# Where the normalised GLA outputs live between the apply step and the delayed store

A Trainium2 kernel in Tile, reviewed for correctness before it was run.

## The reference

~~~python
import jax, jax.numpy as jnp
from jax import lax
import numpy as np
D_MODEL = 1024
BATCH = 1
SEQ = 1024
DEPTH = 1
GRID_W = 64
CTX_LEN = 256
NA_HEADS = 8
NA_HEAD_DIM = 64
NA_WIN_ROWS = 8
NA_WIN_COLS = 16
GLA_HEADS = 4
GLA_DK = 64
GLA_DV = 128
GLA_GATE_RANK = 16
GLA_GATE_TAU = 16.0
GLA_LOG_ALPHA_MIN = -1.0
GLA_CHUNK = 64
ROPE_THETA = 10000.0
D_FF = ((8 * D_MODEL + 3 * 256 - 1) // (3 * 256)) * 256
N_MOD = 6
NORM_EPS = 1e-6
NEG_INF = -1e30
NA_WIDTH = NA_HEADS * NA_HEAD_DIM
GLA_QK_WIDTH = GLA_HEADS * GLA_DK
GLA_V_WIDTH = GLA_HEADS * GLA_DV
IN_SPLITS = (NA_WIDTH, NA_WIDTH, NA_WIDTH, GLA_QK_WIDTH, GLA_QK_WIDTH, GLA_V_WIDTH, GLA_V_WIDTH,
             2 * GLA_GATE_RANK, D_MODEL, D_MODEL)
IN_OFFSETS = tuple(int(o) for o in np.cumsum(IN_SPLITS)[:-1])
D_IN = sum(IN_SPLITS)
kernel_name = "hybrid_na_gla_diffusion_block"
def rmsnorm(x, g):
    xf = x.astype(jnp.float32)
    y = xf * lax.rsqrt(jnp.mean(xf * xf, axis=-1, keepdims=True) + NORM_EPS)
    return (y * g.astype(jnp.float32)).astype(x.dtype)
def modulate(h, shift, scale):
    return h * (1 + scale) + shift
def heads(t, n):
    return t.reshape(*t.shape[:-1], n, -1)
def flip(t):
    return jnp.flip(t, axis=1)
def axial_rope(x, row_pos, col_pos):
    half = x.shape[-1] // 2
    n = half // 2
    freqs = ROPE_THETA ** (-jnp.arange(n, dtype=jnp.float32) / n)
    def rotate(xa, pos):
        ang = pos.astype(jnp.float32)[:, None] * freqs
        cos = jnp.cos(ang)[None, :, None, :]
        sin = jnp.sin(ang)[None, :, None, :]
        x1 = xa[..., :n].astype(jnp.float32)
        x2 = xa[..., n:].astype(jnp.float32)
        return jnp.concatenate([x1 * cos - x2 * sin, x1 * sin + x2 * cos], axis=-1)
    out = jnp.concatenate([rotate(x[..., :half], row_pos), rotate(x[..., half:], col_pos)], axis=-1)
    return out.astype(x.dtype)
def log_decay(z_lr, w_alpha, b_alpha):
    B, L, _ = z_lr.shape
    z = jnp.einsum('bldr,drk->bldk', z_lr.reshape(B, L, 2, GLA_GATE_RANK), w_alpha) + b_alpha
    la = jnp.maximum(jax.nn.log_sigmoid(z.astype(jnp.float32)) / GLA_GATE_TAU, GLA_LOG_ALPHA_MIN)
    la = la.reshape(B, L, 2, GLA_HEADS, GLA_DK)
    return la[:, :, 0], la[:, :, 1]
def gla_chunked(q, k, v, log_a, s0):
    B, L, H, dk = q.shape
    dv = v.shape[-1]
    n = L // GLA_CHUNK
    f32 = jnp.float32
    qc = q.astype(f32).reshape(B, n, GLA_CHUNK, H, dk)
    kc = k.astype(f32).reshape(B, n, GLA_CHUNK, H, dk)
    vc = v.astype(f32).reshape(B, n, GLA_CHUNK, H, dv)
    b = jnp.cumsum(log_a.astype(f32).reshape(B, n, GLA_CHUNK, H, dk), axis=2)
    b_last = b[:, :, -1:]
    q_dec = qc * jnp.exp(b)
    k_inv = kc * jnp.exp(-b)
    k_end = kc * jnp.exp(b_last - b)
    incl = jnp.tril(jnp.ones((GLA_CHUNK, GLA_CHUNK), dtype=bool))
    att = jnp.where(incl, jnp.einsum('bnihd,bnjhd->bnhij', q_dec, k_inv), 0.0)
    o_intra = jnp.einsum('bnhij,bnjhv->bnihv', att, vc)
    u = jnp.einsum('bnjhd,bnjhv->bnhdv', k_end, vc)
    decay = jnp.exp(b_last[:, :, 0])
    def step(s, inp):
        d_n, u_n = inp
        return d_n[..., None] * s + u_n, s
    _, s_prev = lax.scan(step, s0.astype(f32), (jnp.moveaxis(decay, 1, 0), jnp.moveaxis(u, 1, 0)))
    o_inter = jnp.einsum('bnihd,nbhdv->bnihv', q_dec, s_prev)
    return (o_intra + o_inter).reshape(B, L, H, dv)
def gla_final_state(k, v, log_a):
    b = jnp.cumsum(log_a.astype(jnp.float32), axis=1)
    w = jnp.exp(b[:, -1:] - b)
    return jnp.einsum('blhd,blhv->bhdv', k.astype(jnp.float32) * w, v.astype(jnp.float32))
def gla_bidir(q, k, v, la_f, la_b, s0_f, s0_b):
    o_f = gla_chunked(q, k, v, la_f, s0_f)
    o_b = flip(gla_chunked(flip(q), flip(k), flip(v), flip(la_b), s0_b))
    return o_f + o_b
def neighborhood_attention(q, k, v, k_ctx, v_ctx, rpb):
    B, L, H, Dh = q.shape
    rows = L // GRID_W
    kh = min(NA_WIN_ROWS, rows)
    kw = NA_WIN_COLS
    r = jnp.arange(rows)
    row_start = jnp.clip(r - kh // 2, 0, rows - kh)
    key_rows = row_start[:, None] + jnp.arange(kh)[None, :]
    cidx = jnp.arange(GRID_W)
    col_start = jnp.clip(cidx - kw // 2, 0, GRID_W - kw)
    in_win = (cidx[None, :] >= col_start[:, None]) & (cidx[None, :] < col_start[:, None] + kw)
    mask = jnp.broadcast_to(in_win[:, None, :], (GRID_W, kh, GRID_W)).reshape(GRID_W, kh * GRID_W)
    dr = key_rows - r[:, None]
    dc = jnp.clip(cidx[None, :] - cidx[:, None], -(kw - 1), kw - 1)
    bias = rpb.astype(jnp.float32)[:, dr[:, None, :, None] + NA_WIN_ROWS - 1,
                                   dc[None, :, None, :] + kw - 1]
    bias = bias.reshape(H, rows, GRID_W, kh * GRID_W)
    qg = q.reshape(B, rows, GRID_W, H, Dh)
    kb = k.reshape(B, rows, GRID_W, H, Dh)[:, key_rows].reshape(B, rows, kh * GRID_W, H, Dh)
    vb = v.reshape(B, rows, GRID_W, H, Dh)[:, key_rows].reshape(B, rows, kh * GRID_W, H, Dh)
    scale = NA_HEAD_DIM ** -0.5
    s_loc = jnp.einsum('brqhd,brkhd->bhrqk', qg, kb).astype(jnp.float32) * scale + bias
    s_loc = jnp.where(mask, s_loc, NEG_INF)
    s_ctx = jnp.einsum('brqhd,bkhd->bhrqk', qg, k_ctx).astype(jnp.float32) * scale
    p = jax.nn.softmax(jnp.concatenate([s_loc, s_ctx], axis=-1), axis=-1).astype(v.dtype)
    n_loc = kh * GRID_W
    o = (jnp.einsum('bhrqk,brkhd->brqhd', p[..., :n_loc], vb)
         + jnp.einsum('bhrqk,bkhd->brqhd', p[..., n_loc:], v_ctx))
    return o.reshape(B, L, H * Dh)
def context_attention(q, k, v):
    s = jnp.einsum('bqhd,bkhd->bhqk', q, k).astype(jnp.float32) * NA_HEAD_DIM ** -0.5
    p = jax.nn.softmax(s, axis=-1).astype(v.dtype)
    o = jnp.einsum('bhqk,bkhd->bqhd', p, v)
    return o.reshape(*o.shape[:2], -1)
def merge_branches(o_na, o_gla, og, m_a, m_b, gla_norm_g, w_br_na, w_br_gla, w_o):
    o_gla = rmsnorm(o_gla, gla_norm_g)
    o_gla = o_gla.reshape(*o_gla.shape[:2], -1).astype(og.dtype) * jax.nn.silu(og)
    y = jax.nn.sigmoid(m_a) * (o_na @ w_br_na) + jax.nn.sigmoid(m_b) * (o_gla @ w_br_gla)
    return y @ w_o
def swiglu(h, w_gate, w_up, w_down):
    return (jax.nn.silu(h @ w_gate) * (h @ w_up)) @ w_down
def setup_inputs(seed: int = 0) -> dict:
    key = jax.random.key(seed)
    ks = jax.random.split(key, 21)
    def nrm(k, shape, s):
        return jax.random.normal(k, shape, jnp.float32) * s
    L = DEPTH
    return {
        "x": nrm(ks[0], (BATCH, SEQ, D_MODEL), 1.0),
        "c": nrm(ks[1], (BATCH, D_MODEL), 1.0),
        "ctx": nrm(ks[2], (BATCH, CTX_LEN, D_MODEL), 1.0),
        "c_ctx": nrm(ks[3], (D_MODEL,), 1.0),
        "w_mod": nrm(ks[4], (L, D_MODEL, N_MOD * D_MODEL), 0.5 * D_MODEL ** -0.5),
        "b_mod": nrm(ks[5], (L, N_MOD * D_MODEL), 0.02),
        "norm1_g": 1.0 + nrm(ks[6], (L, D_MODEL), 0.05),
        "norm2_g": 1.0 + nrm(ks[7], (L, D_MODEL), 0.05),
        "w_in": nrm(ks[8], (L, D_MODEL, D_IN), D_MODEL ** -0.5),
        "na_q_norm_g": 1.0 + nrm(ks[9], (L, NA_HEAD_DIM), 0.05),
        "na_k_norm_g": 1.0 + nrm(ks[10], (L, NA_HEAD_DIM), 0.05),
        "na_rpb": nrm(ks[11], (L, NA_HEADS, 2 * NA_WIN_ROWS - 1, 2 * NA_WIN_COLS - 1), 0.5),
        "gla_w_alpha": nrm(ks[12], (L, 2, GLA_GATE_RANK, GLA_QK_WIDTH), GLA_GATE_RANK ** -0.5),
        "gla_b_alpha": 1.0 + nrm(ks[13], (L, 2, GLA_QK_WIDTH), 0.5),
        "gla_norm_g": 1.0 + nrm(ks[14], (L, GLA_DV), 0.05),
        "w_branch_na": nrm(ks[15], (L, NA_WIDTH, D_MODEL), NA_WIDTH ** -0.5),
        "w_branch_gla": nrm(ks[16], (L, GLA_V_WIDTH, D_MODEL), GLA_V_WIDTH ** -0.5),
        "w_out": nrm(ks[17], (L, D_MODEL, D_MODEL), D_MODEL ** -0.5),
        "w_ffn_gate": nrm(ks[18], (L, D_MODEL, D_FF), D_MODEL ** -0.5),
        "w_ffn_up": nrm(ks[19], (L, D_MODEL, D_FF), D_MODEL ** -0.5),
        "w_ffn_down": nrm(ks[20], (L, D_FF, D_MODEL), D_FF ** -0.5),
    }
def reference(x, c, ctx, c_ctx, w_mod, b_mod, norm1_g, norm2_g, w_in, na_q_norm_g, na_k_norm_g, na_rpb,
              gla_w_alpha, gla_b_alpha, gla_norm_g, w_branch_na, w_branch_gla, w_out,
              w_ffn_gate, w_ffn_up, w_ffn_down):
    B, L, _ = x.shape
    t = jnp.arange(L)
    row_pos, col_pos = t // GRID_W, t % GRID_W
    for layer in range(DEPTH):
        mod = jax.nn.silu(c) @ w_mod[layer] + b_mod[layer]
        mod_c = jax.nn.silu(c_ctx) @ w_mod[layer] + b_mod[layer]
        sh1, sc1, g1, sh2, sc2, g2 = jnp.split(mod[:, None, :], N_MOD, axis=-1)
        sh1c, sc1c, g1c, sh2c, sc2c, g2c = jnp.split(mod_c, N_MOD, axis=-1)
        (wq_na, wk_na, wv_na, wq_g, wk_g, wv_g, w_og, w_lr, w_ma, w_mb) = jnp.split(w_in[layer], IN_OFFSETS, axis=1)
        h = modulate(rmsnorm(x, norm1_g[layer]), sh1, sc1)
        hc = modulate(rmsnorm(ctx, norm1_g[layer]), sh1c, sc1c)
        k_na_c = rmsnorm(heads(hc @ wk_na, NA_HEADS), na_k_norm_g[layer])
        v_na_c = heads(hc @ wv_na, NA_HEADS)
        k_g_c = heads(hc @ wk_g, GLA_HEADS)
        v_g_c = heads(hc @ wv_g, GLA_HEADS)
        la_f_c, la_b_c = log_decay(hc @ w_lr, gla_w_alpha[layer], gla_b_alpha[layer])
        s_ctx_f = gla_final_state(k_g_c, v_g_c, la_f_c)
        s_ctx_b = gla_final_state(flip(k_g_c), flip(v_g_c), flip(la_b_c))
        (q_na, k_na, v_na, q_g, k_g, v_g, og, z_lr, m_a, m_b) = jnp.split(h @ w_in[layer], IN_OFFSETS, axis=-1)
        q_na = rmsnorm(heads(q_na, NA_HEADS), na_q_norm_g[layer])
        k_na = rmsnorm(heads(k_na, NA_HEADS), na_k_norm_g[layer])
        o_na = neighborhood_attention(q_na, k_na, heads(v_na, NA_HEADS), k_na_c, v_na_c, na_rpb[layer])
        q_g = axial_rope(heads(q_g, GLA_HEADS), row_pos, col_pos) * GLA_DK ** -0.5
        k_g = axial_rope(heads(k_g, GLA_HEADS), row_pos, col_pos)
        la_f, la_b = log_decay(z_lr, gla_w_alpha[layer], gla_b_alpha[layer])
        o_g = gla_bidir(q_g, k_g, heads(v_g, GLA_HEADS), la_f, la_b, s_ctx_f, s_ctx_b)
        mix = merge_branches(o_na, o_g, og, m_a, m_b, gla_norm_g[layer],
                             w_branch_na[layer], w_branch_gla[layer], w_out[layer])
        if layer + 1 < DEPTH:
            q_na_c = rmsnorm(heads(hc @ wq_na, NA_HEADS), na_q_norm_g[layer])
            o_na_c = context_attention(q_na_c, k_na_c, v_na_c)
            s_zero = jnp.zeros((B, GLA_HEADS, GLA_DK, GLA_DV), jnp.float32)
            q_g_c = heads(hc @ wq_g, GLA_HEADS) * GLA_DK ** -0.5
            o_g_c = gla_bidir(q_g_c, k_g_c, v_g_c, la_f_c, la_b_c, s_zero, s_zero)
            mix_c = merge_branches(o_na_c, o_g_c, hc @ w_og, hc @ w_ma, hc @ w_mb, gla_norm_g[layer],
                                   w_branch_na[layer], w_branch_gla[layer], w_out[layer])
            ctx = ctx + g1c * mix_c
            hc2 = modulate(rmsnorm(ctx, norm2_g[layer]), sh2c, sc2c)
            ctx = ctx + g2c * swiglu(hc2, w_ffn_gate[layer], w_ffn_up[layer], w_ffn_down[layer])
        x = x + g1 * mix
        h2 = modulate(rmsnorm(x, norm2_g[layer]), sh2, sc2)
        x = x + g2 * swiglu(h2, w_ffn_gate[layer], w_ffn_up[layer], w_ffn_down[layer])
    return x
_drawn_inputs = setup_inputs
def setup_inputs(seed=0):
    import zlib
    import numpy as np
    out = dict(_drawn_inputs(seed))
    spreads = {}
    factors = {'ctx': 3.096,
     'b_mod': 2.77,
     'norm1_g': 5.008,
     'norm2_g': 3.565,
     'na_q_norm_g': 8.0,
     'na_k_norm_g': 8.0,
     'na_rpb': 8.0,
     'gla_norm_g': 8.0}
    for name, (base, spread) in spreads.items():
        noise = np.random.default_rng([zlib.crc32(name.encode()), seed]).standard_normal(out[name].shape)
        drawn = base * np.exp(spread * noise) if base else spread * noise
        out[name] = __import__('jax').numpy.asarray(drawn.astype(out[name].dtype))
    for name, factor in factors.items():
        out[name] = (out[name] * factor).astype(out[name].dtype)
    return out
~~~

## The kernel before

This version deadlocked:

~~~text
DeadlockException: Deadlock detected!
Tile on_6439 (needed by I-6440, InstTensorTensor from kernel.py::847) is waiting for a slot of tag 'st' of pool 'stg' (bufs=3); all of that tag's slots are held by on_6375, on_6377, on_6437.
Tile ogt_6595 (needed by I-6596, InstDMACopy from kernel.py::854) is waiting for a slot of tag 'sb' of pool 'stg' (bufs=3); all of that tag's slots are held by ogt_6540, ogt_6549, ogt_6586.
Tile raw_7168 (needed by I-7169, InstDMACopy from kernel.py::193) is waiting for a slot of tag 'raw' (without tag= or offset=, a tile's tag is its name) of pool 'rawp' (bufs=3); all of that tag's slots are held by X_6448, X_6450, raw_7162.
Tile w_hi_7164 (needed by I-7166, InstTensorCopy from kernel.py::185) is waiting for a slot of tag 'w' of pool 'wp' (bufs=8); all of that tag's slots are held by w_hi_6471, w_hi_6477, w_hi_6862, w_hi_6868, w_lo_6472, w_lo_6478, w_lo_6863, w_lo_6869.
Tile psd_6536 (needed by I-6537, InstMatmult from kernel.py::127) is waiting for a slot of tag 'mm' of pool 'mm' (bufs=2); all of that tag's slots are held by psd_6313, psd_6481.
If the tiles on a line above must be live at the same time, raise bufs= for their tag or give some of them another tag.
  line 1359, in kernel: with _tile.TileContext(nc) as tc:
~~~

Parts that the change does not touch are left out, as marked.

~~~python
from contextlib import ExitStack, nullcontext
import numpy as np
import concourse.bass as bass
import concourse.tile as tile
from concourse import mybir
from concourse.masks import make_identity
from concourse._compat import with_exitstack
F32 = mybir.dt.float32
F32R = mybir.dt.float32r
AF = mybir.ActivationFunctionType
ALU = mybir.AluOpType
AX = mybir.AxisListType
PSUM = bass.MemoryType.PSUM
DRAM = bass.MemoryType.DRAM
P = 128
D = 1024
T = 1024
TC = 256
KT = D // P
NT = T // P
NTC = TC // P
ROWS = 16
GW = 64
NAH = 8
GH = 4
DFF = 2816
NG = DFF // 256
EPS = 1e-6
HD = 2
NGV = 2
NPRE = 4
HP = 400
BO = 1
HQ = 0
TPI = 2
HT = 0
FE = 1
NE = 1
PO = 0
NWM = 3
NJ = 5
NWX = 1
FC = ((), (), (), (0, 1), (2, 3), (4,), (5, 6), (7,), ())
XL = ((4, 5), (6, 7), (8,), (9,), (), (), (), (), ())
F1 = ((), (), (0, 1), (2, 3), (4,), (5,), (6,), (7,), ())
NS = 2
SQ_ACT = False
OORD = (0, 0, 1, 1)
FIN = 2
SAX = 0
F6 = 0
NPB = 3
NAO = False
ORD = "f2 t0 l t1 w f1 a0 t2 f1 a1 f1 a2 p".split()
FG = 0
FSTART = 8
PREP = (2, 2, 2, 0)
NPH = 2
NPREP = 1
NORM_ACT = 1
NF = lambda i: i and i % 3 == 0
GATE = (None,) * 10
BIG = 1e30
NX2 = 8
NEARLY = 3
SWQ = 0
NWE = 2
LPOOL = 0
EE = [None] * 11
NTAIL = 2
CX = 1
ZH = 4
MID = 6
FK = 1
FQ = 1
FE_ = 1
FU = 1
# ... lines 78 to 84 left out
AP_ = 0
# ... lines 86 to 117 left out
):
    nc = tc.nc
    ACT, DVE, POOL, SP = nc.scalar, nc.vector, nc.gpsimd, nc.sync
    sched = mybir.DependencyInfo(mybir.DependencyClass.NoSync, mybir.DependencyReason.SCHED_ONLY)
    order = {"on": False, "last": None}
    class Ordered:
        def __getattr__(self, name):
            op = getattr(nc.tensor, name)
            def issue(*args, **kw):
                r = op(*args, **kw)
                if order["on"]:
                    if order["last"] is not None:
                        tc.add_manual_dep(r.ins, order["last"].ins.name, sched, reason="order")
# ... lines 131 to 133 left out
    PE = Ordered()
    def in_order(on):
        order.update(on=on, last=None)
    dram = ctx.enter_context(tc.tile_pool(name="dram", bufs=1, space=DRAM))
    q_d = dram.tile([T, D], F32, name="q_d")
    k_d = dram.tile([T, D], F32, name="k_d")
    v_d = dram.tile([T, 512], F32, name="v_d")
    kc_d = dram.tile([TC, D], F32, name="kc_d")
    vc_d = dram.tile([TC, 512], F32, name="vc_d")
    gqk_d = dram.tile([T, 512], F32, name="gqk_d")
    gv_d = dram.tile([T, 512], F32, name="gv_d")
    gkc_d = dram.tile([TC, 256], F32, name="gkc_d")
    ein_d = dram.tile([4 * P, T + TC], F32, name="ein_d")
    ex_d = dram.tile([4 * P, T], F32, name="ex_d")
    gvc_d = dram.tile([TC, 512], F32, name="gvc_d")
    og_d = dram.tile([512, T], F32, name="og_d")
    ma_d = dram.tile([D, T], F32, name="ma_d")
    mb_d = dram.tile([D, T], F32, name="mb_d")
    ona_d = dram.tile([512, T], F32, name="ona_d")
    ogl_d = dram.tile([512, T], F32, name="ogl_d")
    x2_d = dram.tile([T, D], F32, name="x2_d")
    z_d = dram.tile([32, T + TC], F32, name="z_d")
    mod_d = dram.tile([4, D], F32, name="mod_d")
    s_d = dram.tile([7 * NG * P, 512], F32, name="s_d")
    def pool(name, bufs=1, side="left", space=None):
        kw = {"space": space} if space is not None else {}
        return tc.tile_pool(name=name, bufs=bufs, side=side, reuse_waits="tile", **kw)
    const = ctx.enter_context(tc.tile_pool(name="const", bufs=1))
    rawp = ctx.enter_context(tc.tile_pool(name="rawp", bufs=3))
    small = ctx.enter_context(tc.tile_pool(name="small", bufs=4))
    stg = ctx.enter_context(tc.tile_pool(name="stg", bufs=3))
    def page(name, dt=F32, cols=512, tag="st"):
        return stg.tile([P, cols], dt, tag=tag, name=name)
    ident = const.tile([P, P], F32, name="ident")
    make_identity(nc, ident)
    edge = ctx.enter_context(pool("edge", side="right"))
    ones = edge.tile([P, 2], F32, name="ones")
    DVE.memset(ones, 1.0)
    nhalf = edge.tile([P, 16], F32, name="nhalf")
    DVE.memset(nhalf, -0.5)
    cs_in = const.tile([P, KT, 2], F32, name="cs_in")
    SP.dma_start(cs_in, cT)
    sel_sb = const.tile([P, 2], F32, name="sel_sb")
    n1_sb = const.tile([P, KT], F32, name="n1_sb")
    n2_sb = const.tile([P, KT], F32, name="n2_sb")
    bcol = const.tile([P, 32], F32, name="bcol")[:, 0:16]
    qg_sb = const.tile([P, 1], F32, name="qg_sb")
    kg_sb = const.tile([P, 1], F32, name="kg_sb")
    qgn = const.tile([P, 1], F32, name="qgn")
    marks = {}
    def hi_lo(hi, lo, src, lo_eng=None, after=None, part=None):
        c = ACT.copy(hi, src)
        if after is not None:
            tc.add_manual_dep(c.ins, marks[after].ins.name, sched, reason="order")
# ... lines 188 to 190 left out
    def load_page(pl, src, k0, per, ncols, tag, scale_row=None, lo_eng=None, after=None, bufs=8):
        raw = rawp.tile([P, per, ncols], F32, tag="raw", name="raw")
# ... lines 193 to 195 left out
        hi = pl.tile([P, per, ncols], F32R, tag=tag, name="w_hi", bufs=bufs)
        lo = pl.tile([P, per, ncols], F32R, tag=tag, name="w_lo", bufs=bufs)
# ... lines 198 to 213 left out
    def rms_scale(ss, n):
        w = ss.shape[1]
        r = small.tile([P, w], F32, tag=f"r{w}", name="r")
# ... lines 217 to 222 left out
    hh = hp.tile([P, KT, T], F32R, name="hh")
    hl = hp.tile([P, KT, T], F32R, name="hl")
    with ExitStack() as sa:
        hcp = sa.enter_context(pool("hcp"))
        ones_r = hcp.tile([P, P], F32R, name="ones_r")
        ACT.copy(ones_r, ones[:, 0:1].broadcast_to([P, P]))
        cs = hcp.tile([P, KT, 32], F32, name="cs")
        DVE.memset(cs, 0.0)
        cth = hcp.tile([P, KT, 4], F32, name="cth")[:, :, 0:2]
# ... lines 232 to 234 left out
        hch = hcp.tile([P, KT, TC], F32R, name="hch")
        hcl = hcp.tile([P, KT, TC], F32R, name="hcl")
# ... lines 237 to 244 left out
        with ExitStack() as ss_:
# ... lines 246 to 250 left out
            def load_wm(kt):
                wm = wmp.tile([P, KT, 2, P], F32, tag="wm", name="wm")
# ... lines 253 to 255 left out
            def load_x(t):
                xt = xp.tile([P, D], F32, name=f"xt{t}")
                src = x[t * P:(t + 1) * P, :] if t < NT else xc[(t - NT) * P:(t - NT + 1) * P, :]
                SP.dma_start(xt, src)
                junk = rawp.tile([P, D], F32, tag="raw", name="junk")
                ssq = small.tile([P, 1], F32, tag="ssq", name="ssq")
# ... lines 262 to 265 left out
            bs1 = hcp.tile([P, 32], F32, name="bs1")[:, 0:KT]
            ab = hcp.tile([P, KT, 2, 2], F32, name="ab")
            def modulation(kt, wm):
                mp = tps.tile([P, 2, P], F32, tag="mp", name="mp")
# ... lines 270 to 273 left out
                mr = wmp.tile([P, 2, P], F32, tag="mr", name="mr", bufs=2)
                DVE.tensor_copy(mr, mp)
                mc = tps.tile([P, 2, 2], F32, tag="mp", name="mc")
# ... lines 277 to 281 left out
            def features(kt, i):
                s = slice(i * 512, (i + 1) * 512)
                tx = tps.tile([P, 512], F32, tag="tx", name="tx", bufs=2)
                for t in range(4):
                    PE.transpose(tx[:, t * P:(t + 1) * P], xs[4 * i + t][:, kt * P:(kt + 1) * P], ident)
                ht = page("ht")
                DVE.tensor_scalar(ht, tx, ab[:, kt, 1, 0:1], ab[:, kt, 0, 0:1], op0=ALU.mult, op1=ALU.add)
                hi_lo(hh[:, kt, s], hl[:, kt, s], ht)
            def ctx_features(kt):
                tcx = tps.tile([P, 512], F32, tag="tx", name="tcx", bufs=2)
                for t in range(NTC):
                    PE.transpose(tcx[:, t * P:(t + 1) * P], xs[NT + t][:, kt * P:(kt + 1) * P], ident)
                hct = page("hct", tag="sb", cols=TC)
                DVE.tensor_scalar(hct, tcx[:, 0:TC], ab[:, kt, 1, 1:2], ab[:, kt, 0, 1:2], op0=ALU.mult, op1=ALU.add)
                hi_lo(hch[:, kt, :], hcl[:, kt, :], hct, POOL)
# ... lines 297 to 315 left out
            for kt in range(KT):
# ... lines 317 to 322 left out
                for t in range(NPRE):
                    if kt == 0:
                        pre.append(jps.tile([P, 512], F32, tag="j", name="psj"))
# ... lines 326 to 336 left out
        cos_sb = jp.tile([P, NT, 64], F32, name="cos_sb", bufs=1)
        SP.dma_start(cos_sb, cos_t)
        sin_sb = jp.tile([P, NT, 32], F32, name="sin_sb", bufs=1)
# ... lines 340 to 349 left out
        def norm_heads(ps, dst, t):
            sq = jp.tile([P, 512], F32, tag="sq", name="sq")
            ACT.activation(sq, ps, AF.Square)
            ssq = small.tile([P, NAH], F32, tag="ssq8", name="ssq8")
            DVE.tensor_reduce(ssq, sq.rearrange("p (h d) -> p h d", h=NAH), axis=AX.X, op=ALU.add)
            r = rms_scale(ssq, 64)
            st = jp.tile([P, NAH, 2, 64], F32, tag="st", name="st")
# ... lines 357 to 360 left out
        def mod_units():
            for s in range(4):
                acc = jp.tile([P, D], F32, tag="acc", name="acc", bufs=1)
                POOL.memset(acc, 0.0)
                SP.dma_start(acc[0:1], b_row[0:1, (2 + s) * D:(3 + s) * D])
                for k in range(KT):
                    wm = jp.tile([P, D], F32, tag="wm", name="wm2", bufs=3)
                    SP.dma_start(wm, w_mod[k * P:(k + 1) * P, (2 + s) * D:(3 + s) * D])
                    DVE.scalar_tensor_tensor(acc, wm, cs[:, k, 0:1], acc, op0=ALU.mult, op1=ALU.add)
                    if k == KT - 1:
                        for c in range(2):
                            c_ = slice(c * 512, (c + 1) * 512)
                            parts = [page("parts", F32R, tag=tg) for tg in ("st", "sb")]
                            hi_lo(parts[0], parts[1], acc[:, c_])
                            mp = mps.tile([P, 512], F32, tag="mp", name="mp2")
                            for u in range(2):
                                PE.matmul(mp, ones_r, parts[u], start=u == 0, stop=u == 1)
                            mr = page("mr2", tag="sb")
                            ACT.copy(mr[0:1], mp[0:1])
                            SP.dma_start(mod_d[s:s + 1, c_], mr[0:1])
                    yield
        def gate_stream():
            wz_raw = jp.tile([P, KT, 32], F32, name="wz_raw", bufs=1)
            SP.dma_start(wz_raw, w_in[:, 3072:3104].rearrange("(k p) n -> p k n", p=P))
            wz = jp.tile([P, KT, 64], F32R, name="wz", bufs=1)
            hi_lo(wz[:, :, 0:32], wz[:, :, 32:64], wz_raw)
            for a, b, n, i0, o in ((hh, hl, 512, 0, 0), (hh, hl, 512, 512, 512), (hch, hcl, 256, 0, 1024)):
                ps = jps.tile([P, 512], F32, tag="j", name="psz")
# ... lines 389 to 391 left out
                sz = jp.tile([P, 512], F32, tag="sq", name="sz")
# ... lines 393 to 395 left out
        zs = jp.tile([96, T + TC], F32R, name="zs", bufs=1)
        w2 = jp.tile([96, 2 * GH, 64], F32R, name="w2", bufs=1)
        rst = jp.tile([P, 512], F32, name="rst", bufs=1)
        DVE.memset(rst, 1.0)
        DVE.memset(rst[:, 0::GW], 0.0)
        ba = jp.tile([P, 4], F32, name="ba", bufs=1)
# ... lines 402 to 405 left out
        def gate_parts():
            for o, n in ((0, 512), (512, 512), (1024, 256)):
                za = page("za")[0:96, 0:n]
                for u in range(3):
                    SP.dma_start(za[32 * u:32 * u + 32], z_d[:, o:o + n])
                hi_lo(zs[:, o:o + n], zs[64:96, o:o + n], za, part=slice(64, 96))
            w2r = page("w2r")
            DVE.memset(w2r, 0.0)
            for u in range(3):
# ... lines 415 to 419 left out
        def gate_units():
            gate_parts()
            yield
            for a in range(4):
                back = a % 2
                w2a = w2[:, 2 * a:2 * a + 2].rearrange("p h k -> p (h k)")
                la = jp.tile([P, T + TC], F32, tag="la", name="la", bufs=1)
                for o, n in ((0, 512), (512, 512), (1024, 256)):
                    ps = mps.tile([P, 512], F32, tag="mp", name="psl")
# ... lines 429 to 435 left out
                cum = jp.tile([P, T + TC], F32, tag="cum", name="cum", bufs=1)
# ... lines 437 to 441 left out
                nl = small.tile([P, 1], F32, tag="nl", name="nl")
                end = T if back else T + TC - 1
                DVE.tensor_scalar_mul(nl, cum[:, end:end + 1], -1.0)
                ein = jp.tile([P, T + TC], F32, tag="la", name="ein", bufs=1)
# ... lines 446 to 455 left out
        for job, c0 in (("q", 0), ("k", 512), ("v", 1024), ("gqk", 1536), ("gv", 2048)):
# ... lines 457 to 465 left out
            for t in range(NT if job == "q" else NT + NTC):
# ... lines 467 to 473 left out
                else:
                    nj += 1
                    ps = (jps, jpb)[nj % 2].tile([P, 512], F32, tag="j", name="psj")
# ... lines 477 to 481 left out
                elif job == "v":
                    sv = jp.tile([P, 512], F32, tag="sq", name="sv")
                    ACT.copy(sv, ps)
                    store_rows(v_d if t < NT else vc_d, t, sv)
                elif job == "gv":
                    sv = jp.tile([P, 512], F32, tag="sq", name="sgv")
# ... lines 488 to 492 left out
                elif half:
                    st = jp.tile([P, 256], F32, tag="st", name="stc")
                    ACT.copy(st, ps[:, 256:])
                    SP.dma_start(gkc_d[(t - NT) * P:(t - NT + 1) * P, :], st)
                else:
                    t1 = jp.tile([P, 8, 64], F32, tag="sq", name="t1")
                    DVE.tensor_tensor(t1, ps.rearrange("p (h d) -> p h d", h=8),
                                      cos_sb[:, t].unsqueeze(1).broadcast_to([P, 8, 64]), op=ALU.mult)
                    t2 = jp.tile([P, 8, 2, 2, 16], F32, tag="t2", name="t2")
# ... lines 502 to 507 left out
                    st = jp.tile([P, 8, 64], F32, tag="st", name="str")
# ... lines 509 to 512 left out
    def dense_units():
        for ch in range(10):
# ... lines 515 to 517 left out
            for m in range(2):
                for hf in range(2):
                    ts_ = slice(hf * 512, (hf + 1) * 512)
                    ps = mm.tile([P, 512], F32, tag="mm", name="psd")
                    for k in range(KT):
                        mm3(ps, [k], cut(w, slice(m * P, (m + 1) * P)),
                            ((lambda k: hh[:, k, ts_]), (lambda k: hl[:, k, ts_])), first=k == 0, last=k == KT - 1)
                        if k < KT - 1:
                            yield
                    st = page("std")
                    ACT.activation(st, ps, AF.Tanh, scale=0.5)
                    if job == "og":
# ... lines 530 to 538 left out
    mF = gc.tile([P, P], F32, name="mF")
    SP.dma_start(mF, mask_f)
    mB = gc.tile([P, P], F32, name="mB")
    SP.dma_start(mB, mask_b)
    gg = gc.tile([P, 16], F32, name="gg")[:, 0:1]
    SP.dma_start(gg, gla_g)
    ggh = gc.tile([P, 16], F32, name="ggh")[:, 0:1]
    DVE.tensor_scalar_mul(ggh, gg, 0.5)
    with ExitStack() as sn:
        npl = sn.enter_context(pool("npl", side="right"))
        nps = sn.enter_context(pool("nps", space=PSUM))
        nmask = npl.tile([P, 5, P], F32, name="nmask")
        SP.dma_start(nmask, na_mask)
        vds = {}
        def na_prepare(h):
            qd = rawp.tile([P, 8, P], F32, tag="raw", name="qd")
            SP.dma_start(qd, q_d[:, h * P:(h + 1) * P].rearrange("(c p) f -> p c f", p=P))
            kd = npl.tile([P, 10, P], F32, tag="kd", name="kd")
            SP.dma_start(kd[:, 0:8], k_d[:, h * P:(h + 1) * P].rearrange("(c p) f -> p c f", p=P))
            SP.dma_start(kd[:, 8:10], kc_d[:, h * P:(h + 1) * P].rearrange("(c p) f -> p c f", p=P))
            if h % 2 == 0:
                vd = vds[h] = npl.tile([P, 10, P], F32, tag="vd", name="vd")
                SP.dma_start(vd[:, 0:8], v_d[:, h * 64:h * 64 + P].rearrange("(c p) f -> p c f", p=P))
                SP.dma_start(vd[:, 8:10], vc_d[:, h * 64:h * 64 + P].rearrange("(c p) f -> p c f", p=P))
            bias = npl.tile([P, 5, P], F32, tag="bias", name="bias", bufs=2)
# ... lines 564 to 568 left out
            vhl = npl.tile([P, 10, 2, 64], F32R, tag="vhl", name="vhl", bufs=2)
            hi_lo(vhl[:, :, 0, :], vhl[:, :, 1, :], vd[:, :, po:po + 64], POOL)
            qh = npl.tile([P, T], F32R, tag="qh", name="qh", bufs=2)
            ql = npl.tile([P, T], F32R, tag="ql", name="ql", bufs=2)
            ks = npl.tile([P, T + TC], F32R, tag="ks", name="ks", bufs=2)
            heads[h] = bias, vhl, qh, ql, ks
            yield
            for i in range(3):
                n = 4 if i < 2 else 2
                tp = nps.tile([P, 512], F32, tag="T", name="tpk", bufs=2)
# ... lines 579 to 585 left out
            for i in range(2):
                tp = nps.tile([P, 512], F32, tag="T", name="tpq", bufs=2)
# ... lines 588 to 593 left out
        def na_logits(h, c2):
            bias, vhl, qh, ql, ks = heads[h]
            cp = nps.tile([P, 2, TC], F32, tag="C", name="cp")
# ... lines 597 to 601 left out
            for ci in range(2):
# ... lines 603 to 605 left out
                lp = nps.tile([P, 512], F32, tag="L", name="lp", bufs=2)
# ... lines 607 to 611 left out
        def na_weights(h, c2, cp, lps):
            bias = heads[h][0]
            mn = small.tile([P, 2], F32, tag="mn", name="mn")
            DVE.tensor_reduce(mn, cp, axis=AX.X, op=ALU.min)
            mx = small.tile([P, 2], F32, tag="mx", name="mx")
            sums = small.tile([P, 2, 2], F32, tag="sums", name="sums")
            blocks, pbs, ns = [], [], []
            for ci, (lp, k0, k1, nl) in enumerate(lps):
                c = 2 * c2 + ci
                bs = bias[:, 0:5:2] if 0 < c < 7 else (bias[:, 1:3] if c == 7 else bias[:, 2:4])
                pb = npl.tile([P, 640], F32, tag="pb", name="pb", bufs=NPB)
# ... lines 623 to 632 left out
            rs = small.tile([P, 2], F32, tag="rs", name="rs")
# ... lines 634 to 641 left out
        def na_out(h, c2, ahead, blocks, pbs, ns):
            vhl = heads[h][1]
            pv = nps.tile([P, 2, 2, P], F32, tag="pv", name="pv")
            parts = {}
            def turn(g):
                grp = blocks[4 * g:4 * g + 4]
                nb = len(grp)
                pt = nps.tile([P, 4, P], F32, tag="T", name="pt", bufs=2)
                for u, (ci, j, kt) in enumerate(grp):
                    PE.transpose(pt[:, u], pbs[ci][:, j * P:(j + 1) * P], ident)
                phl = parts[g] = npl.tile([P, 2, 4, P], F32R, tag="phl", name="phl", bufs=NPH)
# ... lines 653 to 672 left out
            t1 = npl.tile([P, 2, P], F32, tag="t1", name="t1n")
# ... lines 674 to 682 left out
        def prepare(h, n):
            if h < NAH:
                if h not in preps:
                    preps[h] = na_prepare(h)
                for _ in range(n):
                    next(preps[h], None)
                    if order["on"] and n < 9:
                        fill(FG)
        prepare(0, 9)
# ... lines 692 to 695 left out
        for s, (h, c2) in enumerate(steps):
            if h % 2 == 0 and c2 == 0:
                oT = npl.tile([P, T], F32, tag="oT", name="oT")
# ... lines 699 to 703 left out
        in_order(False)
    gp = sg.enter_context(pool("gp", side="right"))
    gps = sg.enter_context(pool("gps", space=PSUM))
    def gla_load(p):
        t = {}
        c_ = slice(p * P, (p + 1) * P)
        gk = t["gk"] = gp.tile([P, NT + NTC, P], F32, tag="gk", name="gk")
# ... lines 711 to 713 left out
        for d in range(2):
            r_ = slice((2 * p + d) * P, (2 * p + d + 1) * P)
            E = gp.tile([P, T + TC], F32, tag=f"E{d}", name="E")
            SP.dma_start(E, ein_d[r_, :])
            t["E"].append(E)
        for d in range(2):
            r_ = slice((2 * p + d) * P, (2 * p + d + 1) * P)
            X = rawp.tile([P, T], F32, tag="raw", name="X")
            SP.dma_start(X, ex_d[r_, :])
            t["X"].append(X)
        gq = t["gq"] = gp.tile([P, NT, P], F32, tag="gq", name="gq")
        SP.dma_start(gq, gqk_d[:, c_].rearrange("(c p) f -> p c f", p=P))
        gv = t["gv"] = gp.tile([P, NT + NTC, 2, P], F32, tag="gv", name="gv")
        v_ = slice(2 * p * P, 2 * (p + 1) * P)
        SP.dma_start(gv[:, 0:NT].rearrange("p c u v -> p c (u v)"), gv_d[:, v_].rearrange("(c p) f -> p c f", p=P))
        SP.dma_start(gv[:, NT:].rearrange("p c u v -> p c (u v)"), gvc_d[:, v_].rearrange("(c p) f -> p c f", p=P))
        return t
    def turned(src, n):
        tp = gps.tile([P, 512], F32, tag="r", name="tr", bufs=2)
        for j in range(n):
            PE.transpose(tp[:, j * P:(j + 1) * P], src(j), ident)
        return tp
    def both(p, n, tag):
        return [gp.tile([P, n], F32, tag=f"{tag}{d}", name=tag) for d in range(2)]
    def gla_keys(t):
        E, X, gk = t["E"], t["X"], t["gk"]
        dec = t["dec"] = [small.tile([P, ROWS], F32, tag=f"dec{d}", name="dec") for d in range(2)]
        for d in range(2):
            DVE.tensor_copy(dec[d], X[d].rearrange("p (a b) -> p a b", a=ROWS)[:, :, 0 if d else GW - 1])
        kT = t["kT"] = both(t, T, "kT")
        for i in range(2):
            s = slice(i * 512, (i + 1) * 512)
            tp = turned(lambda j: gk[:, 4 * i + j, :], 4)
            for d in range(2):
                DVE.tensor_tensor(kT[d][:, s], tp, E[d][:, s], op=ALU.mult)
            fill(FK)
        tp = turned(lambda j: gk[:, NT + j, :], NTC)
        for d in range(2):
            DVE.tensor_tensor(E[d][:, T:], tp[:, 0:TC], E[d][:, T:], op=ALU.mult)
        for d, eng in ((0, DVE), (1, POOL)):
            eng.tensor_tensor(E[d][:, 0:T].rearrange("p (a b) -> p a b", a=ROWS),
                              kT[d].rearrange("p (a b) -> p a b", a=ROWS),
                              dec[d].unsqueeze(2).broadcast_to([P, ROWS, GW]), op=ALU.mult)
    def gla_queries(t):
        X, gq = t["X"], t["gq"]
        qT = t["qT"] = both(t, T, "qT")
        for i in range(2):
            s = slice(i * 512, (i + 1) * 512)
            tp = turned(lambda j: gq[:, 4 * i + j, :], 4)
            for d in range(2):
                DVE.scalar_tensor_tensor(qT[d][:, s], tp, 0.125, X[d][:, s], op0=ALU.mult, op1=ALU.mult)
            fill(FQ)
    def gla_ends(t, d):
        ke = t["E"][d]
        ket = gp.tile([P, NT + NTC, P], F32, tag=f"ket{d}", name="ket")
        t.setdefault("ket", []).append(ket)
        for i in (2, 0, 1) if d == 0 else (2, 1, 0):
            n = 4 if i < 2 else 2
            tp = turned(lambda j: ke[:, (4 * i + j) * P:(4 * i + j + 1) * P], n)
            ACT.copy(ket[:, 4 * i:4 * i + n].rearrange("p a b -> p (a b)"), tp[:, 0:n * P])
            fill(FE_)
    def gla_sums(t, d):
        ket, gv = t["ket"][d], t["gv"]
        S = gp.tile([P, ROWS, P], F32, tag=f"S{d}", name="S")
        t.setdefault("S", []).append(S)
        def bank():
            return gps.tile([P, 4, P], F32, tag="q", name="pu", bufs=4)
        pu = bank()
        for j in range(NTC):
            for u in range(2):
                PE.matmul(pu[64 * u:64 * u + 64, 0], ket[:, NT + j, 64 * u:64 * u + 64], gv[:, NT + j, u],
                          start=j == 0, stop=j == NTC - 1, skip_group_check=True)
        ACT.copy(S[:, ROWS - 1 if d else 0], pu[:, 0])
        for i8 in (8, 0) if d else (0, 8):
            pus = [bank() for _ in range(2)]
            for j in range(4):
                for odd in range(2):
                    o, c = 64 * odd, i8 // 2 + j
                    for u in range(2):
                        PE.matmul(pus[odd][64 * u:64 * u + 64, j], ket[o:o + 64, c, 64 * u:64 * u + 64],
                                  gv[o:o + 64, c, u], start=True, stop=True, skip_group_check=True)
            for odd in (1, 0) if d else (0, 1):
                ns = [(j, i8 + 2 * j + odd + (-1 if d else 1)) for j in range(4)]
                ns = [(j, n) for j, n in ns if 0 <= n < ROWS]
                (j0, n0), (j1, n1) = ns[0], ns[-1]
                ACT.copy(S[:, n0:n1 + 1:2], pus[odd][:, j0:j1 + 1])
            fill(FU)
    def gla_scan(t):
        (Sf, Sb), (df, db) = t["S"], t["dec"]
        for n in range(ROWS - 1):
            DVE.scalar_tensor_tensor(Sf[:, n + 1], Sf[:, n], df[:, n:n + 1], Sf[:, n + 1], op0=ALU.mult, op1=ALU.add)
            m = ROWS - 1 - n
            DVE.scalar_tensor_tensor(Sb[:, m - 1], Sb[:, m], db[:, m:m + 1], Sb[:, m - 1], op0=ALU.mult, op1=ALU.add)
    def gla_scores(t, i):
        kT, qT = t["kT"], t["qT"]
        sc = [[gps.tile([P, 4, P], F32, tag="q", name="sc", bufs=4) for _ in range(2)] for _ in range(2)]
        for d in range(2):
            for j in range(4):
                s = slice((4 * i + j) * P, (4 * i + j + 1) * P)
                for u in range(2):
                    r_ = slice(64 * u, 64 * u + 64)
                    PE.matmul(sc[u][d][:, j], kT[d][r_, s], qT[d][r_, s], start=True, stop=True)
        t["A", i] = []
        for u in range(2):
            A = gp.tile([P, 4, P], F32, tag=f"A{i}", name="A", bufs=2)
            A2 = page("A2", tag="sb").rearrange("p (a b) -> p a b", a=4)
            DVE.tensor_tensor(A, sc[u][0], mF.unsqueeze(1).broadcast_to([P, 4, P]), op=ALU.mult)
            DVE.tensor_tensor(A2, sc[u][1], mB.unsqueeze(1).broadcast_to([P, 4, P]), op=ALU.mult)
            (POOL if AP_ else DVE).tensor_tensor(A, A, A2, op=ALU.add)
            t["A", i].append(A)
    def gla_apply(t, i):
        qT, S, gv, A = t["qT"], t["S"], t["gv"], t["A", i]
        po = [gps.tile([P, 4, P], F32, tag="q", name="po", bufs=4) for _ in range(2)]
        for u in range(2):
            for j in range(4):
                PE.matmul(po[u][:, j], A[u][:, j], gv[:, 4 * i + j, u], start=j == 0, stop=False, skip_group_check=True)
        for j in range(4):
            for d in range(2):
                for odd in range(2):
                    n, o = 2 * (4 * i + j) + odd, 64 * odd
                    for u in range(2):
                        r_ = slice(64 * u, 64 * u + 64)
                        PE.matmul(po[u][o:o + 64, j], qT[d][r_, n * 64:n * 64 + 64], S[d][r_, n], start=False, stop=d == 1,
                                  skip_group_check=True)
        ss = small.tile([P, 2, 4], F32, tag="ss8", name="ss8")
        for u in range(2):
            sq = page("sqo", tag="sb").rearrange("p (a b) -> p a b", a=4)
            ACT.activation(sq, po[u], AF.Square)
            DVE.tensor_reduce(ss[:, u], sq, axis=AX.X, op=ALU.add)
        r = rms_scale(ss.rearrange("p u a -> p (u a)"), P)
        ons = []
        for u in range(2):
            on = page("on").rearrange("p (a b) -> p a b", a=4)
            DVE.tensor_tensor(on, po[u], r[:, 4 * u:4 * u + 4].unsqueeze(2).broadcast_to([P, 4, P]), op=ALU.mult)
            ons.append(on)
        t["on", i] = ons
    def gla_store(t, p, i):
        for u in range(2):
            h = 2 * p + u
            ogt = page("ogt", tag="sb")
            SP.dma_start(ogt, og_d[h * P:(h + 1) * P, i * 512:(i + 1) * 512])
            on = t["on", i][u]
            pt = turned(lambda j: on[:, j], 4)
            DVE.scalar_tensor_tensor(ogt, pt, ggh, ogt, op0=ALU.mult, op1=ALU.mult)
            SP.dma_start(ogl_d[h * P:(h + 1) * P, i * 512:(i + 1) * 512], ogt)
    in_order(True)
    late = None
    for p in range(2):
        t = gla_load(p)
        fill(F0[p])
        gla_keys(t)
        if late:
            fill(2)
            gla_store(*late, 0)
        fill(F1_)
        gla_queries(t)
        if late:
            gla_store(*late, 1)
        fill(F2_)
        gla_ends(t, 0)
        fill(F3_)
        gla_sums(t, 0)
        gla_ends(t, 1)
        fill(F3_)
        gla_sums(t, 1)
        gla_scan(t)
        gla_scores(t, 0)
        fill(F4_)
        gla_scores(t, 1)
        fill(F5_)
        gla_apply(t, 0)
        fill(2)
        gla_apply(t, 1)
        late = (t, p)
    fill(F6_)
    gla_store(*late, 0)
    fill(3)
    gla_store(*late, 1)
    in_order(False)
    fill(1000)
    sg.close()
    sd = ExitStack()
    yp = ctx.enter_context(pool("yp", 8, side="right"))
    up0 = ctx.enter_context(pool("up0", 2, side="right"))
    yt = [[yp.tile([P, 2, 512], F32, tag="y", name="y") for _ in range(4)] for _ in range(2)]
    y = lambda hf, f: yt[hf][f // 2][:, f % 2, :]
    def branch_units(pl, o_d, w_d, gate_d, first):
        w = lambda c: load_w(pl, w_d[:, c * 512:(c + 1) * 512], 4, 512, tag="wb", bufs=4)
        wc = w(0)
        o = load_w(pl, o_d, 4, 1024, tag="o")
        yield
        for c in range(2):
            for hf in range(2):
                ts_ = slice(hf * 512, (hf + 1) * 512)
                for m in range(4):
                    f = 4 * c + m
                    ta = page("ta", tag="sb")
                    SP.dma_start(ta, gate_d[f * P:(f + 1) * P, ts_])
                    ps = mm.tile([P, 512], F32, tag="mm", name="psb")
                    mm3(ps, range(4), cut(wc, slice(m * P, (m + 1) * P)), cut(o, ts_))
                    if first:
                        DVE.scalar_tensor_tensor(y(hf, f), ta, 1.0, ps, op0=ALU.add, op1=ALU.mult)
                    else:
                        DVE.scalar_tensor_tensor(ta, ta, 1.0, ps, op0=ALU.add, op1=ALU.mult)
                        DVE.tensor_tensor(y(hf, f), y(hf, f), ta, op=ALU.add)
            if c == 0:
                wc = w(1)
        yield
    with pool("d1", 8, side="right") as d1p:
        bu = branch_units(d1p, ona_d, w_na, ma_d, True)
        next(bu)
        next(bu)
    s1.close()
    with pool("d2", 8) as d2p:
        bu = branch_units(d2p, ogl_d, w_gla, mb_d, False)
        next(bu)
        next(bu)
    bp = ctx.enter_context(pool("bp"))
    B11, B21 = (bp.tile([P, 2, 4, 512], F32R, tag="b", name=n, bufs=2) for n in ("B11", "B21"))
    a2 = bp.tile([P, KT, 2], F32, name="a2")[:, :, 0:1]
    b2 = bp.tile([P, KT, 2], F32, name="b2")[:, :, 0:1]
    h2s = ExitStack()
    h2p = h2s.enter_context(pool("h2p"))
    h2 = [[h2p.tile([P, 4, 512], F32, name=f"h2_{i}{j}") for j in range(2)] for i in range(2)]
    with nc.allow_non_contiguous_dma(reason="one column per feature tile"):
        SP.dma_start(b2[:, :, 0], mod_d[1].rearrange("(k p) -> p k", p=P))
        SP.dma_start(a2[:, :, 0], mod_d[2].rearrange("(k p) -> p k", p=P))
    DVE.scalar_tensor_tensor(a2[:, :, 0], a2[:, :, 0], 1.0, n2_sb, op0=ALU.add, op1=ALU.mult)
    xps = sd.enter_context(pool("xps", 2, side="right", space=PSUM))
    def lhs_pages(src, g, pl=rawp, bufs=3):
        raws = []
        for j in range(2):
            raw = pl.tile([P, 4, 256], F32, tag="raw", name="raw", bufs=bufs)
            SP.dma_start(raw, src[j * 512:(j + 1) * 512, g * 256:(g + 1) * 256].rearrange("(k p) n -> p k n", p=P))
            raws.append(raw)
        a11, a21 = raws[0][:, :, 0:P], raws[0][:, :, P:]
        a12, a22 = raws[1][:, :, 0:P], raws[1][:, :, P:]
        ops_ = {}
        def put(n, t):
            pg_ = yp.tile([P, 2, 4, P], F32R, tag="y", name="w_" + n)
            hi_lo(pg_[:, 0], pg_[:, 1], t, POOL)
            ops_[n] = pg_
        def sums(eng=DVE, after=None):
            s1, s2, s3, s4 = (stg.tile([P, 4, P], F32, tag=tg, name="sc") for tg in ("st", "sb", "st", "sb"))
            a = eng.tensor_tensor(s1, a21, a22, op=ALU.add)
            if after:
                tc.add_manual_dep(a.ins, marks[after].ins.name, sched, reason="order")
            eng.tensor_tensor(s2, s1, a11, op=ALU.subtract)
            eng.tensor_tensor(s3, a11, a21, op=ALU.subtract)
            eng.tensor_tensor(s4, a12, s2, op=ALU.subtract)
            return s1, s2, s3, s4
        return ops_, put, sums, (a11, a12, a22)
    rhs = {"P1": "B11", "P2": "B21", "P3": "B22", "P4": "T4", "P5": "T1", "P6": "T2", "P7": "T3"}
# ... lines 967 to 978 left out
    def first_block(ops_):
        X = xps.tile([P, 512], F32, tag="X", name="fX")
        u2 = up0.tile([P, 512], F32, tag="u2", name="u2")
# ... lines 982 to 984 left out
    with ExitStack() as so:
# ... lines 986 to 989 left out
        for c in range(2):
            g1b = up0.tile([P, 512], F32, tag="u2", name="g1b")
            SP.dma_start(g1b, mod_d[0:1, c * 512:(c + 1) * 512].broadcast_to([P, 512]))
            wos.append(load_w(wop, w_out[:, c * 512:(c + 1) * 512], KT, 512, tag=f"w{c}", scale_row=g1b))
        def project(t):
# ... lines 995 to 997 left out
            for u in range(2):
                a = stg.tile([P, 4, P], F32R, tag="st", name="yh")
                b = stg.tile([P, 4, P], F32R, tag="sb", name="yl")
# ... lines 1001 to 1007 left out
            xt = rawp.tile([P, D], F32, tag="raw", name="xt2")
            SP.dma_start(xt, x[s, :])
            tm = rawp.tile([P, D], F32, tag="raw", name="tm")
            for c in range(2):
                ps = mm.tile([P, 512], F32, tag="mm", name="pso")
# ... lines 1013 to 1016 left out
            ssq = small.tile([P, 1], F32, tag="ssq", name="ssq2")
# ... lines 1018 to 1021 left out
        def transposed(tm):
            tp = ops.tile([P, KT, P], F32, tag="tp", name="tp2", bufs=2)
# ... lines 1024 to 1064 left out
        for n in ("B22", "T2", "T3", "T1", "T4"):
            tb[n] = tpl.tile([P, 2, 4, 512], F32R, name=n)
# ... lines 1067 to 1098 left out
    def first_rows(g):
        if g < 3:
            return rawp.tile([P, 2, 512], F32, tag="raw", name="wr")
        i = g - 3
        if i % 4 == 0:
            rows.append(bp.tile([P, 4, 2, 512], F32, tag="b", name="rows", bufs=2))
        return rows[-1][:, i % 4]
    def down_pages(ar, wt, eng):
        a = yp.tile([P, 2, 512], F32R, tag="y", name="a")
        hi_lo(a[:, 0], a[:, 1], ar)
        w = yp.tile([P, 2, 512], F32R, tag="y", name="wd")
# ... lines 1110 to 1115 left out
    def blocks_of(src, g, done, pre=None):
# ... lines 1117 to 1127 left out
        Y, Z, W = (fps.tile([P, 512], F32, tag=n, name="f" + n) for n in "YZW")
        u3 = up.tile([P, 512], F32, tag="u3", name="u3")
        u6 = up.tile([P, 512], F32, tag="u6", name="u6")
# ... lines 1131 to 1138 left out
        if g == NG - 1 and src is w_up:
            for i in range(NEARLY):
                ar = page("ar", tag="st" if i < 3 else "sb")
                SP.dma_start(ar, s_d[i * P:(i + 1) * P, :])
                w_pages.append(w_rows(first_rows(i), i, 0))
# ... lines 1144 to 1159 left out
    for g in range(NG):
# ... lines 1161 to 1164 left out
        def gate_done(m, hf, src):
            t1 = up.tile([P, 512], F32, tag="t1", name="t1f", bufs=6)
# ... lines 1167 to 1169 left out
        SE = POOL if LPOOL and g == NG - 1 else DVE
        def up_done(m, hf, src):
# ... lines 1172 to 1176 left out
            else:
                s3, s2, s4 = (up.tile([P, 512], F32, tag="s", name="sa", bufs=3) for _ in range(3))
# ... lines 1179 to 1188 left out
    with ExitStack() as sf:
# ... lines 1190 to 1192 left out
        def weights(n, g):
            if n < 3:
                m = n - 1
                wr[g, m] = (w_pages[g] if m == 0 and g < len(w_pages) else
                            w_rows(fp.tile([P, 2, 512], F32, name=f"wr{g}{m}") if m else first_rows(g), g, m))
                return wr[g, m][:, 0]
            b11, b12, b21, b22 = (wr[g, i][:, j] for i in range(2) for j in range(2))
            if n == 6:
                DVE.tensor_tensor(b11, b12, b11, op=ALU.subtract)
                t2 = fp.tile([P, 512], F32, tag="t2", name="t2", bufs=2)
# ... lines 1203 to 1209 left out
        def step(n, g):
            if n == 1 and g < NEARLY:
                weights(n, g)
                return early[g]
            ar = page("ar")
            r0 = (NG * (n - 1) + g) * P
            SP.dma_start(ar, s_d[r0:r0 + P, :])
# ... lines 1217 to 1223 left out
        def banks():
            return [dps.tile([P, 512], F32, tag="d", name="psdn") for _ in range(4)]
# ... lines 1226 to 1240 left out
        def load_x2(hf, c):
            for i in range(4):
                t = fp.tile([P, 512], F32, tag="x2", name="x2t", bufs=NX2)
                SP.dma_start(t, x2_d[at(hf, c, i)])
                resid[hf, c, i] = t
        def emit(hf, c, i, v):
            ot = page("ot", tag="sb")
            DVE.tensor_tensor(ot, v, g2b[:, c * 512:(c + 1) * 512], op=ALU.mult)
            x2t = resid[hf, c, i]
            DVE.tensor_tensor(x2t, x2t, ot, op=ALU.add)
            SP.dma_start(out[at(hf, c, i)], x2t)
        def p1(i):
            u2.append(fp.tile([P, 512], F32, name=f"u2{i}"))
# ... lines 1254 to 1256 left out
        def p7(i):
            u3.append(fp.tile([P, 512], F32, name=f"u3{i}"))
# ... lines 1259 to 1265 left out
        def p3(i):
            ot = page("ot", tag="sb")
            DVE.tensor_tensor(ot, W[i], g2b[:, 512:], op=ALU.mult)
            DVE.tensor_tensor(u2[i], u2[i], ot, op=ALU.add)
            SP.dma_start(out[at(0, 1, i)], u2[i])
        X = banks()
        multiply(1, X, True, p1)
        g2b = fp.tile([P, D], F32, name="g2b")
# ... lines 1274 to 1276 left out
        Y = banks()
        multiply(6, Y, True, p6)
        Z = banks()
        multiply(7, Z, True, p7)
        load_x2(1, 1)
        W = banks()
# ... lines 1283 to 1346 left out
def kernel(**inputs):
# ... lines 1348 to 1353 left out
    for name, a in _arrange(inputs).items():
        a = np.ascontiguousarray(a)
        arrays[f"in_{name}_dram"] = a
        args.append(nc.dram_tensor(f"in_{name}_dram", a.shape, _mybir.dt.from_np(a.dtype), kind="ExternalInput").ap())
    args.append(nc.dram_tensor("out_0_dram", (T, D), _mybir.dt.float32, kind="ExternalOutput").ap())
# ... lines 1359 to 1363 left out
~~~

## The change

The GLA loop keeps each head pair's normalised outputs until the next pair has started, so that the transposes and gated stores of `gla_store` overlap with the next pair's keys and queries. Four such tiles are live at once, which the shared three-slot staging tag could not hold. The change puts each `on` tile in the `gp` pool under tag `A{i}`. That tag already has two slots of the same shape, and its score tiles are finished by the time the outputs are written, so no SBUF is added.

~~~diff
--- before.py
+++ after.py
@@ -842,9 +842,9 @@
             DVE.tensor_reduce(ss[:, u], sq, axis=AX.X, op=ALU.add)
         r = rms_scale(ss.rearrange("p u a -> p (u a)"), P)
         ons = []
         for u in range(2):
-            on = page("on").rearrange("p (a b) -> p a b", a=4)
+            on = gp.tile([P, 4, P], F32, tag=f"A{i}", name="on", bufs=2)
             DVE.tensor_tensor(on, po[u], r[:, 4 * u:4 * u + 4].unsqueeze(2).broadcast_to([P, 4, P]), op=ALU.mult)
             ons.append(on)
         t["on", i] = ons
     def gla_store(t, p, i):
~~~

## The check

The check is the build for the chip, then a run in the instruction-level simulator with its race detector on. The run must end, and the outputs must be finite and agree with the reference within bounds. The ways it can end:

A. it passes
B. a data race: two accesses to the same memory (SBUF, PSUM or DRAM) that nothing orders, a PSUM bank conflict among them
C. a semaphore race: a wait that different increments can meet, or an increment or clear that is not ordered with a wait and can change what the wait sees
D. deadlock or hang: instructions wait on each other for ever, whether the build finds the cycle, the simulator stops, or the run times out
E. NaN or inf turns up in an output or on the way
F. wrong values: finite, but they differ from the reference by more than the check allows
G. a read of memory that was never written or still holds another tile's data, or an access out of bounds
H. the build refuses the kernel: no space, an operand or instruction that the hardware rules do not allow, or a check of the builder such as low-precision accumulation
I. the chip stops the program with an error

## The review, before the run

**Cause of the reported deadlock.** `gla_apply(t, 0)` and `gla_apply(t, 1)` each make two `on` tiles, and `gla_store` reads them only in the next trip of `p`. That is four live tiles on `st`, which has 3 slots. `on_6439` is the fourth.

The other four lines of the report follow from it:
- `std` pages queue behind `on_6439` on `st`, so `psd_6313` and `psd_6481` are not evacuated and `mm` is full.
- PE is chained in program order by `add_manual_dep`, so the transposes that free `ogt` cannot run.
- The `w` and `raw` pages wait on dense matmuls that are stuck the same way.

**Slots of `A{i}` after the change (least trusted place).** First writes on `A0`, in code order:
1. Two `A` tiles in `gla_scores(t, 0)` for p=0.
2. Two `on` tiles in `gla_apply(t, 0)`.
3. Two `A` tiles for p=1.
4. Two `on` tiles for p=1.

The last readers of `A` are `PE.matmul(po[u][:, j], A[u][:, j], ...)`. Those matmuls precede the `DVE.tensor_tensor(on, po[u], ...)` that needs the slot, and `on` already depends on them through `po`. No `A` tile is read after an `on` needs its slot, so at most 2 of 2 slots are live.

The `on` tiles die at the transposes in `gla_store(*late, 0)`, after `gla_keys(t)`, and `gla_store(*late, 1)`, after `gla_queries(t)`. Both come before `gla_scores(t, 0)` and `gla_scores(t, 1)` of p=1, which next ask for `A0` and `A1`. For p=1 the stores follow the loop and precede `sg.close()`, so `gp` is still open.

**Other tags, counted in code order.**
- `st`: in this phase only `std` remains visible, one page per finished dense sum.
- `sb`, 3 slots: `A2`, `sqo` and `ogt` each finish within one trip of `u`.
- `r`, 2 slots: each turned bank is consumed before the next is needed.
- `q`, 4 slots: four `sc` banks are consumed before the next four; `po` uses two per apply.
- `raw`, 3 slots: two `X` tiles until `gla_queries` finishes, plus one dense raw page. The report shows pages made one at a time: `raw_7162`, `w_hi_7164`, `raw_7168`.
- `gp` tiles with one slot (`gv`, `qT`, `S0`, `S1`): p=1 writes them after `gla_apply` of p=0 in code.

With every live set within its slots, first writes in code order per tag and PE in code order, the earliest unissued instruction can always proceed.

**Races.** `on` over `A` is PE read then DVE write. `A` of p=1 over `on` is PE transpose read then DVE write. Both are tile releases, which the framework turns into waits. The addition stays on DVE because `AP_ = 0`.

**Shapes and space.** `[P, 4, P]` F32 with `bufs=2` matches the `A` declaration exactly, so the tag does not grow. `on[:, j]` is still a 128×128 slice for `turned`. The old page was the same 512 columns rearranged.

**Reads of unwritten data.** Each `on` is fully written before its transposes. `og_d` must be filled by dense units before the `ogt` load. Part of that order is not shown, but the change does not move it.

**Numerics.** The arithmetic is identical. In `po`, only j=0 carries `start`. The Trainium skill's page "PSUM — Partial Sum Buffer" says this clears the written-bits of the whole bank, so later columns overwrite first and then accumulate. That matches the code. Scan indices in `S` cover 0 to 15 in both directions.

**Residual doubt.** A second deadlock in the hidden lines of `dense_units` or `fill`, or a value error that the earlier deadlock kept from being seen.

Chances: A 0.85, B 0.02, C 0.01, D 0.06, E 0.01, F 0.02, G 0.01, H 0.01, I 0.01.

Forecast: A.

## The result

The version passed the check. It also gave the right result on a Trainium2 chip.

## Why

**What the two runs decide.** The earlier version deadlocked. This one passed the check and was right on a Trainium2 chip. The diff is one line: `on` moves from tag `st` of `stg` (3 slots) to tag `A{i}` of `gp` (`bufs=2`).

**The old cycle, in code order.** Each trip of `p` makes four `on` tiles. The report names on_6375, on_6377, on_6437 and on_6439, then X_6448 and X_6450. Two `X` tiles come from `gla_load`, which follows the applies only between the first and second trip. So these are the four of p=0.
- on_6439 is first written after the other three, which hold all of `st`. They are released by the transposes in `gla_store(*late, ...)`, one trip later.
- The page `std` that evacuates psd_6313 comes after on_6439. Had it come earlier it would have had its slot first, and the holders are all `on`. So it queues behind on_6439, and psd_6313 stays in `mm`.
- psd_6536 comes later and needs an `mm` slot. It stands before ogt_6540, hence before the store's transposes.
- `tc.add_manual_dep(r.ins, order["last"].ins.name, ...)` keeps PE in code order, so those transposes wait behind psd_6536. The circle closes.

The cycle needed the dense pages to share `st` with tiles kept across a trip. The new line separates them.

**Two slots of `A{i}`.** The order on each tag is two `A`, two `on`, two `A`, two `on`.
- `on` over `A`: the last reader of `A` is `PE.matmul(po[u][:, j], A[u][:, j], ...)`. The write of `on` reads `po[u]` and `r`, and `r` comes from the sums of both `po` banks. Both `A` tiles are therefore finished before either `on` is written.
- `A` of p=1 over `on` of p=0: the readers of `on` are the transposes in the two `gla_store` calls. Both calls stand before `gla_scores(t, 0)` in the loop.

**Changes that this count would no longer clear (not run).**
- A single tag `A` for both `i`, still with two slots. `gla_scores(t, 1)` stands before `gla_apply(t, 0)`, so in code order four `A` tiles would be wanted on two slots. Two of the second scores' `q` banks would wait for `A` slots, and the `po` matmuls that free those slots need two `q` banks; they get them only if the `A2` products run ahead of the blocked `A` products and free the other two.
- Moving the two stores after `gla_scores(t, 1)`. The `sc` tiles that feed `A` in the first scores would keep two `q` banks, waiting for slots held by `on`. The second scores need four banks, so their matmuls would block PE ahead of the transposes that free `on`.
- Putting `on` on `sb`. It too has three slots, shared with `A2`, `sqo` and `ogt`.

**Space and values.** Shape, dtype and `bufs=2` equal those of `A`, so the tag does not grow. `on[:, j]` is still a 128-column slice, and the arithmetic is unchanged.

**Not settled.** No run shows whether raising `bufs` of `stg` would also have passed, or how much slack `raw`, `w` and `mm` now have. The lines of `fill` and parts of `dense_units` are left out, so their exact interleaving with the GLA steps is inferred from the tile numbers.

## On a chip

A simulator pass alone leaves open whether the slot hand-overs between engines and the written-bit behaviour in `po` hold under real timing. The Trainium skill's page "PSUM — Partial Sum Buffer" warns that on trn2 the bits act per 32-partition quadrant and column, and that a mistake gives wrong numbers without an error. For this version the reported correct chip result answers that for the runs made, and nothing shown covers other timings.

## The review in hindsight

The forecast of a pass was right. The step that decided it was the count on the reused tag: "so at most 2 of 2 slots are live". It was closed in both directions, by `po` for `on` over `A`, and by the place of the two `gla_store` calls for `A` over `on`.

The reading of the old report also holds, including the `std` pages queuing behind `on_6439` and PE being chained in program order. That showed the remaining four lines to be consequences, so that one moved tile could clear them all.

One link was shorter than it could be. The review says "`on` already depends on them through `po`", but by data alone one `po[u]` covers only its own `A[u]`. By data alone it is `r`, computed from both banks, that makes either `on` wait for both `A` tiles.

## What to carry to other kernels

When a tile must outlive its loop trip, count every live tile on its tag, and ask which unrelated work is first written on that tag behind the waiter. In a deadlock report, look for the line whose holders are released only later in code, and test whether the other lines follow from it. When a tile is moved to an existing tag, write out the first writes over all trips and check that each old holder's last reader stands before the next writer, on every engine whose order is fixed.
